# A change to a kernel

A Trainium2 kernel in raw Bass. Each change is traced through the code before it is run; then its result is given, and at the end why.

## The inputs

From the reference program:

~~~python
D_MODEL = 1024
BATCH = 1
SEQ = 256
DEPTH = 1
D_MIX = D_MODEL
HG_WIDTH = D_MIX // 2
HG_DK = 128
HG_DV = 128
HG_HEADS = HG_WIDTH // HG_DV
HG_CHUNK = 64
NSA_WIDTH = D_MIX - HG_WIDTH
NSA_DH = 64
NSA_HEADS = NSA_WIDTH // NSA_DH
NSA_KV_HEADS = 2
NSA_GROUP = NSA_HEADS // NSA_KV_HEADS
CMP_LEN = 32
CMP_STRIDE = 16
SLC_LEN = 64
SLC_TOPK = 16
WIN = 512
Q_BLOCK = 128
PLE_DIM = 256
PEER_HEADS = 8
PEER_NKEYS = 128
PEER_N = PEER_NKEYS * PEER_NKEYS
PEER_DKEY = 256
PEER_TOPK = 16
PEER_TOKEN_BLOCK = 128
EPS = 1e-6
KV_WIDTH = NSA_KV_HEADS * NSA_DH
SPLIT_SIZES = (HG_WIDTH, HG_WIDTH, HG_WIDTH, HG_WIDTH, NSA_WIDTH,
               KV_WIDTH, KV_WIDTH, KV_WIDTH, KV_WIDTH, KV_WIDTH, KV_WIDTH, 3 * NSA_HEADS)
SPLIT_POINTS = tuple(int(v) for v in np.cumsum(SPLIT_SIZES)[:-1])
D_IN = int(sum(SPLIT_SIZES))
DEPTH_2 = 2
GRID_W = 64
CTX_LEN = 256
N_MIXERS = 4
HEAD_DIM = 64
ROPE_THETA = 10000.0
NA_HEADS = 16
NA_WIN_H = 8
NA_WIN_W = 16
GQA_HEADS = 16
SWA_HEADS = 16
def setup_inputs(seed=0):
    out = dict(first_inputs(seed))
    for name, value in second_inputs(seed + 1).items():
        if name != "x":
            out[name + "_2"] = value
    return out
def setup_inputs(seed=0):
    import zlib
    import numpy as np
    out = dict(_drawn_inputs(seed))
    spreads = {}
    factors = {'hg_lb_logits': 5.987,
     'hg_out_norm': 4.235,
     'nsa_q_norm': 3.884,
     'nsa_k_norm': 4.191,
     'cmp_pe': 2.918,
     'nsa_out_norm': 3.095,
     'ffn_norm': 2.823,
     'ple_gate_norm': 8.0,
     'ada_b_2': 3.045,
     'norm_mix_2': 8.0,
     'norm_ffn_2': 8.0,
     'norm_final_2': 2.718,
     'na_rpb_2': 8.0,
     'gqa_q_gain_2': 8.0,
     'gqa_k_gain_2': 8.0}
    for name, (base, spread) in spreads.items():
        noise = np.random.default_rng([zlib.crc32(name.encode()), seed]).standard_normal(out[name].shape)
        drawn = base * np.exp(spread * noise) if base else spread * noise
        out[name] = __import__('jax').numpy.asarray(drawn.astype(out[name].dtype))
    for name, factor in factors.items():
        out[name] = (out[name] * factor).astype(out[name].dtype)
    return out
~~~

## The kernel

This version passes the check below. Parts that the changes do not touch are left out, as marked.

~~~python
from contextlib import ExitStack
import numpy as np
import concourse.bass as bass
from concourse import mybir
F32 = mybir.dt.float32
F32R = mybir.dt.float32r
I32 = mybir.dt.int32
BF16 = mybir.dt.bfloat16
U32 = mybir.dt.uint32
ACT = mybir.ActivationFunctionType
ALU = mybir.AluOpType
AX = mybir.AxisListType
P = 128
D = 1024
C = D // P
# ... lines 16 to 40 left out
TT = T + TC
# ... lines 42 to 115 left out
    def at(self, n):
        return self.base + n
    def advance(self, n):
        self.base += n
def build(nc, dr):
    ctx = ExitStack()
    with ctx:
        def sem(name):
            return ctx.enter_context(nc.semaphore(name))
# ... lines 125 to 139 left out
        eps = ctx.enter_context(nc.sbuf_tensor("eps", [P, 1], F32))
        idle = ctx.enter_context(nc.sbuf_tensor("idle", [P, 1], F32))
        mod = ctx.enter_context(nc.sbuf_tensor("mod", [P, LAYERS, N_MOD * C, 2], F32))
# ... lines 143 to 154 left out
        piece_used, raw_used = sem("piece_used"), sem("raw_used")
        x_loaded = [sem(f"x_loaded{i}") for i in range(C // 2)]
        vec_loaded, kon_loaded, mix_loaded, start_set = sem("vec_loaded"), sem("kon_loaded"), sem("mix_loaded"), sem("start_set")
        act_evacuated = signal("act_evacuated")
# ... lines 159 to 227 left out
        def loads(sp, upto):
            for g in range(next_load[0], min(upto, n_pieces)):
# ... lines 230 to 235 left out
                src, w, _, _ = pieces[g]
                sp.dma_start(raw[:, g % RAW, 0:w], src).then_inc(raw_loaded[g % RAW], 16)
# ... lines 238 to 246 left out
        def split_lo(dve, g):
            _, w, _, n = pieces[g]
            dve.wait_ge(hi_done, n + 1)
            dve.tensor_tensor(wlo[:, n % SPLIT, 0:w], raw[:, g % RAW, 0:w], whi[:, n % SPLIT, 0:w].bitcast(F32),
                              ALU.subtract).then_inc(lo_done, 1)
# ... lines 252 to 257 left out
        class Parted:
            def __init__(self, src, parts, chunks, after=0, loaded=None):
                self.src, self.parts, self.chunks, self.after, self.loaded = src, parts, chunks, after, loaded
                self.parted, self.lead = plain_parted, None
            def buffers(self, own):
                pass
            def act(self, act, before):
                if self.loaded:
                    act.wait_ge(self.loaded, 16)
                for c in range(self.chunks):
                    before(c)
                    act.activation(self.parts[0][:, c, :], self.src[:, c, :], ACT.Copy).then_inc(plain_rounded.h, 1)
            def pe(self, pe):
                pass
            def dve(self, dve, before):
                for c in range(self.chunks):
                    before(c)
                    dve.wait_ge(plain_rounded.h, plain_rounded.at(self.after + c + 1))
                    dve.tensor_tensor(self.parts[1][:, c, :], self.src[:, c, :], self.parts[0][:, c, :].bitcast(F32),
                                      ALU.subtract).then_inc(plain_parted.h, 1)
# ... lines 278 to 280 left out
        class Norm:
            def __init__(self, src, n, gain, shift=None, segs=1, parts=None, dst=None, logs=False, early=False, side=0, lead=None, space=None,
                         passes=None):
                self.src, self.n, self.gain, self.shift, self.segs = src, n, gain, shift, segs
                self.parts, self.x, self.logs, self.early = parts, dst, logs, early
                self.root_done, self.rstd_done, self.scaled, self.rounded, self.parted = norm_signals[side]
                self.lead, self.space = lead, space
                self.passes = passes or [tuple(range(segs))]
                self.bank = 4 if lead else 0
            def buffers(self, own):
                def ob(name, shape):
                    return own.enter_context(nc.sbuf_tensor(numbered(name), shape, F32))
                if self.space is not None:
                    self.root, self.rstd = self.space
                else:
                    self.rstd = ob("rstd", [P, self.n])
                    self.root = self.rstd if self.logs else ob("root", [P, self.n])
                if self.x is None:
# ... lines 299 to 301 left out
            def segment(self, s):
                w = self.n // self.segs
                return slice(s * w, s * w + w)
            def load_table(self, act):
                act.activation(idle[:, :], eps[:, :], ACT.Ln if self.logs else ACT.Sqrt)
            def squares(self, act, a, b, by=dve_evacuated, wide=1):
                for c in range(a, b, wide):
                    act.wait_ge(by.h, by.at(c + wide))
                    act.activation(self.x[:, c:c + wide, :], self.src[:, c:c + wide, :], ACT.Square).then_inc(early_squares.h, wide)
            def pool(self, pool, upto, wide=1):
                x = self.x if wide == 1 else self.x.rearrange("p (c w) t -> p c (w t)", w=wide)
                for c in range(1, upto + 1):
# ... lines 314 to 316 left out
                    pool.tensor_tensor(x[:, 0, :], x[:, 0, :], x[:, c, :], ALU.add).then_inc(folded.h, 1)
# ... lines 318 to 330 left out
            def inverse(self, act):
                act.activation(self.root[:, :], ps[:, self.bank, 0:self.n], ACT.Ln if self.logs else ACT.Sqrt,
                               bias=eps[:, :], scale=1.0 / D).then_inc(self.root_done.h, 1)
                if self.logs:
                    act.wait_ge(self.root_done.h, self.root_done.at(1))
                    act.activation(self.rstd[:, :], self.root[:, :], ACT.Exp, scale=-0.5).then_inc(self.rstd_done.h, 1)
            def round(self, act, a, b, before=None, turn=0):
                for c in range(a, b):
                    if before:
                        before(c)
                    act.wait_ge(self.scaled.h, self.scaled.at(turn * C + c + 1))
                    for s in self.passes[turn]:
                        t = self.segment(s)
                        kind, add = (ACT.Copy, {}) if self.shift is None else (ACT.Identity, {"bias": self.shift(c, s)})
                        ins = act.activation(self.parts[0][:, c, t], self.x[:, c, t], kind, **add)
                    ins.then_inc(self.rounded.h, 1)
            def invert(self, dve):
                if not self.logs:
                    dve.wait_ge(self.root_done.h, self.root_done.at(1))
                    dve.reciprocal(self.rstd[:, :], self.root[:, :]).then_inc(self.rstd_done.h, 1)
                dve.wait_ge(self.rstd_done.h, self.rstd_done.at(1))
# ... lines 352 to 375 stand in the diff
                if not self.early:
                    for i in range(C // 2):
                        act.wait_ge(x_loaded[i], 16)
                        act.activation(self.x[:, 2 * i, :], self.src[:, 2 * i, :], ACT.Square).then_inc(squares_done.h, 1)
                    act.wait_ge(start_set, 2)
                    self.load_table(act)
                    act.wait_ge(sums_done.h, sums_done.at(1))
                self.inverse(act)
                if self.parts:
                    self.round(act, 0, C, before)
            def pe(self, pe):
                if self.early:
# ... lines 388 to 393 left out
            def dve(self, dve, before):
# ... lines 395 to 397 left out
                if not self.early:
                    dve.memset(self.ones[:, :], 1.0).then_inc(start_set, 1)
                    dve.memset(eps[:, :], EPS).then_inc(start_set, 1)
                    for i in range(C // 2):
                        one, two = 2 * i, 2 * i + 1
                        dve.wait_ge(x_loaded[i], 16)
                        dve.tensor_tensor(x[:, two, :], self.src[:, two, :], self.src[:, two, :], ALU.mult).then_inc(dve_squares.h, 1)
                        dve.wait_ge(squares_done.h, squares_done.at(i + 1))
                        dve.wait_ge(dve_squares.h, dve_squares.at(i + 1))
                        dve.tensor_tensor(x[:, two, :], x[:, two, :], x[:, one, :], ALU.add).then_inc(pairs_done.h, 1)
                    dve.wait_ge(vec_loaded, 16)
                self.invert(dve)
                self.scale(dve, 0, C, before)
            def end(self):
                turns = len(self.passes)
                for s, n in ((self.root_done, 1), (self.rstd_done, 1), (self.scaled, turns * C)):
                    s.advance(n)
                if self.lead and self.lead.shifts is not None:
# ... lines 416 to 419 left out
                if self.parts:
                    self.rounded.advance(turns * C)
                    self.parted.advance(turns * C)
        class Lead:
            def __init__(self, first, parts, second, shifts=None, sums_at=3, made=None):
                self.first, self.parts, self.shifts, self.sums_at, self.made = first, parts, shifts, sums_at, made
# ... lines 426 to 429 left out
            def act_shift(self, act):
                if self.shifts is not None:
                    if self.made:
                        act.wait_ge(*self.made)
                    for s in range(self.shifts.shape[2]):
                        ins = act.activation(self.parts[0][:, :, s, T:T + 2], self.shifts[:, :, s:s + 1].broadcast_to([P, C, 2]), ACT.Copy)
                    ins.then_inc(lead_rounded.h, 1)
            def dve_shift(self, dve):
                if self.shifts is not None:
# ... lines 439 to 441 left out
                    for s in range(self.shifts.shape[2]):
                        ins = dve.tensor_tensor(self.parts[1][:, :, s, T:T + 2], self.shifts[:, :, s:s + 1].broadcast_to([P, C, 2]),
                                                self.parts[0][:, :, s, T:T + 2].bitcast(F32), ALU.subtract)
                    ins.then_inc(lead_parted.h, 1)
            def upto(self, c):
                return c + 1 + (self.shifts is not None)
            def act(self, act, norm, a, b, by):
                for c in range(a, b):
                    act.wait_ge(by.h, by.at(c + 1))
                    for s in range(norm.segs):
                        ins = act.activation(self.parts[0][:, c, s, 0:T], norm.src[:, c, norm.segment(s)], ACT.Copy, scale=norm.gain(c, s))
                    ins.then_inc(lead_rounded.h, 1)
            def dve(self, dve, norm, a, b):
                for c in range(a, b):
                    dve.wait_ge(lead_rounded.h, lead_rounded.at(self.upto(c)))
                    for s in range(norm.segs):
                        ins = dve.scalar_tensor_tensor(out=self.parts[1][:, c, s, 0:T], in0=norm.src[:, c, norm.segment(s)], scalar=norm.gain(c, s),
                                                       in1=self.parts[0][:, c, s, 0:T].bitcast(F32), op0=ALU.mult, op1=ALU.subtract)
                    ins.then_inc(lead_parted.h, 1)
            def pe(self, pe, norm, folds):
                n = T if self.shifts is None else T + 2
                for c in range(C):
# ... lines 464 to 469 left out
                    for j in range(2):
                        w = c % 4 * 2 * P + j * P
                        for s in range(norm.segs):
                            mm = products(pe, ps[:, norm.segs * j + s, 0:n], [y[:, at % SPLIT, w:w + P] for y in (whi, wlo)],
                                          [y[:, c, s, 0:n] for y in self.parts], c == 0, c == C - 1)
                    if c % 4 == 3:
                        mm.then_inc(piece_used, 1)
                for c in range(C):
# ... lines 478 to 480 left out
                    pe.wait_ge(norm.parted.h, norm.parted.at(c + 1))
                    for j in range(2):
                        w = c % 4 * 2 * P + j * P
                        place, columns, share = self.second(j)
                        mm = products(pe, place, [y[:, at % SPLIT, w:w + P] for y in (whi, wlo)], [y[:, c, columns] for y in norm.parts],
# ... lines 486 to 498 left out
            def dve_end(self, dve, norm):
# ... lines 500 to 505 left out
                norm.scale(dve, 0, C, lambda c: split_lo(dve, at[c]) if c in at else None)
            def finish(self, dve, norm, j):
                if self.shifts is not None:
# ... lines 509 to 511 left out
                    dve.tensor_tensor(place, place, norm.rstd[:, :].rearrange("p (s t) -> p s t", t=T), ALU.mult).then_inc(lead_scaled.h, 1)
            def out(self, act, norm, j, dst, kind):
                act.wait_ge(lead_scaled.h, lead_scaled.at(2 * j + 2))
                for s, place in enumerate(self.places(norm, j)):
                    ins = act.activation(dst[:, s * T:s * T + T], place, kind, bias=lead_bias[:, j, s:s + 1])
                return ins
            def out_low(self, dve, norm, j, low, high):
                for s, place in enumerate(self.places(norm, j)):
                    t = slice(s * T, s * T + T)
                    ins = dve.scalar_tensor_tensor(out=low[:, t], in0=place, scalar=lead_bias[:, j, s:s + 1], in1=high[:, t].bitcast(F32),
                                                   op0=ALU.add, op1=ALU.subtract)
                return ins
            def end(self):
                n = C + (self.shifts is not None)
# ... lines 526 to 532 left out
        def product_stage(first, x, tiles, before=None, sync=None, then=None, last=None, packed=False, woven=None, banks=None, free=None,
# ... lines 534 to 536 left out
            for n_pc, per, width, jobs in tiles:
                outs = []
                for j in jobs:
                    a_n += j[3] is not None
# ... lines 541 to 565 left out
            with ExitStack() as own, nc.Block() as block:
# ... lines 567 to 576 left out
                def _(pe):
# ... lines 578 to 593 left out
                    for t, (n_pc, per, width, jobs) in enumerate(tiles):
# ... lines 595 to 597 left out
                        if freed(t) >= 0:
                            a_out, d_out = spans[freed(t)][1][-1]
                            if a_out:
                                pe.wait_ge(act_evacuated.h, act_evacuated.at(a_out))
                            if d_out:
                                pe.wait_ge(dve_evacuated.h, dve_evacuated.at(d_out))
                        for w in range(g0, g0 + n_pc - (END if t == LAST else 0)):
                            n, wp = parts_of(w, per, width)
                            pe.wait_ge(lo_done, n + 1)
                            for i in range(per):
                                c = (w - g0) * per + i
                                if before and not lead and t == 0:
                                    pe.wait_ge(before.parted.h, before.parted.at(c + 1))
                                if lead and len(before.passes) > 1 and t == LAST:
                                    pe.wait_ge(before.parted.h, before.parted.at(C + c + 1))
# ... lines 613 to 619 left out
                    if then:
# ... lines 621 to 623 left out
                        if a_out:
                            pe.wait_ge(act_evacuated.h, act_evacuated.at(a_out))
# ... lines 626 to 643 left out
                def _(act):
                    def take_out(t):
# ... lines 646 to 649 left out
                        if lead and t == 0:
                            for j, job in enumerate(tiles[t][3]):
                                if job[3] is not None:
                                    job[3](act, j).then_inc(act_evacuated.h, 1)
                            return
                        act.wait_ge(piece_used, pieces[ids[g0 + tiles[t][0] - 1]][3] + 1)
                        for j, job in enumerate(tiles[t][3]):
                            if job[3] is not None:
                                job[3](act, filled(t, j)).then_inc(act_evacuated.h, 1)
# ... lines 659 to 777 left out
        def parted(high, low, scale=1.0):
            return (lambda act, place: act.activation(high, place, ACT.Copy, scale=scale),
                    lambda dve, place: dve.scalar_tensor_tensor(out=low, in0=place, scalar=scale, in1=high.bitcast(F32), op0=ALU.mult, op1=ALU.subtract))
        def copied(n, dst, scale=None):
# ... lines 782 to 787 left out
        class AdaLot:
# ... lines 789 to 813 left out
            def out_act(self, act):
                a, b = self.a, self.b
                act.wait_ge(ada_turned, b)
                for t in range(a, b):
                    to = mod[:, :, :, :].rearrange("p l j s -> p (l j s)")[:, 32 * t:32 * t + 32].rearrange("p (q j s) -> p q j s", q=4, j=4)
                    got = ps[:, self.banks[2], 32 * (t - a):32 * (t - a) + 32].rearrange("p (j q s) -> p q j s", j=4, q=4)
                    ins = act.activation(to, got, ACT.Copy)
                ins.then_inc(ada_out.h, 1)
        mixer = ctx.enter_context(ExitStack())
        def mb(name, shape):
            return mixer.enter_context(nc.sbuf_tensor(name, shape, F32))
# ... lines 825 to 868 left out
        class Woven:
# ... lines 870 to 955 left out
            def dve(self, dve, w):
# ... lines 957 to 992 left out
                if w == 19:
                    dve.wait_ge(act_evacuated.h, act_evacuated.at(4))
                    dve.wait_ge(oml_done, 1)
                    for h in range(HG_HEADS):
                        ins = dve.tensor_scalar(sig[:, h, :], sig[:, h, :], oml[:, h:h + 1], lb[:, h:h + 1], ALU.mult, ALU.add)
# ... lines 998 to 1051 left out
        with ExitStack() as own, nc.Block() as block:
            def ob(name, shape):
                return own.enter_context(nc.sbuf_tensor(name, shape, F32))
# ... lines 1055 to 1066 left out
            S = ob("S", [P, 3, 512])
# ... lines 1068 to 1212 left out
            def _(dve):
                def hg(i):
# ... lines 1215 to 1223 left out
                    if i in (4, 5):
# ... lines 1225 to 1227 left out
                        for h in range(HG_HEADS):
                            end = n * HG_CHUNK + HG_CHUNK - 1
                            o = slice(h * P, h * P + P)
                            ins = dve.scalar_tensor_tensor(out=S[:, n, o], in0=S[:, n - 1, o], scalar=G[:, h, end:end + 1], in1=ps[:, 6 + n % 2, o],
# ... lines 1232 to 1284 left out
                for i in range(NS + 4):
                    if i < NS:
# ... lines 1287 to 1290 left out
                        for half in range(2):
                            slope = float(2.0 ** (-8.0 * (c + NSA_G * half + 1) / NSA_HEADS))
                            ins = dve.scalar_tensor_tensor(out=sc[:, i % 2, half, :].rearrange("p (a t) -> p a t", a=2),
# ... lines 1294 to 1301 left out
                    if 0 <= i - 1 < NS:
# ... lines 1303 to 1311 left out
                        for half in range(2):
                            ins = dve.tensor_scalar(pr[:, u % 3, half, 0:T], pr[:, u % 3, half, 0:T], coef[:, u % 3, 2 * half:2 * half + 1], None, ALU.mult)
# ... lines 1314 to 1323 left out
            def _(act):
# ... lines 1325 to 1332 left out
                for i in range(NS + 3):
# ... lines 1334 to 1351 left out
                    if 0 <= i - 1 < NS:
                        u = i - 1
                        act.wait_ge(nsa_link, 3 * u + 3)
                        for half in range(2):
                            ins = act.activation(pr[:, u % 3, half, T:2 * T], pr[:, u % 3, half, T:2 * T], ACT.Copy, scale=coef[:, u % 3, 2 * half + 1:2 * half + 2])
# ... lines 1357 to 1379 left out
        keys_right.enter_context(nc.sbuf_tensor("right_spacer", [P, 16], F32, side="right"))
        xH = [keys_right.enter_context(nc.sbuf_tensor(n, [P, C, T], F32R, side="right")) for n in ("xT_hi", "xT_lo")]
        def xs(name, shape):
            return x_space.enter_context(nc.sbuf_tensor(name, shape, F32, side="right"))
# ... lines 1384 to 1389 left out
        product_stage(at_wout, aH, wide_tiles(C, T, add_to_tokens), before=Parted(mixT, aH, C), then=ffn_norm)
        mixer.close()
        peer = ctx.enter_context(ExitStack())
        gbuf = peer.enter_context(nc.sbuf_tensor("gated", [P, PK_KEYS, T], F32))
        keys_space = peer.enter_context(ExitStack())
        def pb(name, shape, dt=F32):
            return keys_space.enter_context(nc.sbuf_tensor(name, shape, dt))
# ... lines 1397 to 1445 left out
        with nc.Block() as block:
# ... lines 1447 to 1503 left out
            def _(act):
# ... lines 1505 to 1509 left out
                def weigh(r):
                    act.wait_ge(hot, r + 1)
                    for q in range(BATCH):
                        t = BATCH * r + q
                        ins = act.activation(ohs[:, r % 2, 1, q, :], ohs[:, r % 2, 1, q, :], ACT.Copy, scale=wT[:, t:t + 1])
                    ins.then_inc(hot_weighted, 1)
                for i in range(GROUPS):
# ... lines 1517 to 1523 left out
                    if e:
                        ins = act.activation(place[:, 0:e], place[:, 0:e], ACT.Gelu_apprx_tanh)
                    if e < T:
                        ins = act.activation(gbuf[:, i, e:T], place[:, e:T], ACT.Gelu_apprx_tanh)
# ... lines 1528 to 1670 left out
        def right(name, shape, dt=F32):
            return tokens.enter_context(nc.sbuf_tensor(name, shape, dt, side="right"))
# ... lines 1673 to 1780 left out
        lead_bias = ctx.enter_context(nc.sbuf_tensor("lead_bias", [P, 2, 2], F32))
        ctx.enter_context(nc.sbuf_tensor("wide_spacer", [P, 112], F32))
# ... lines 1783 to 1789 left out
        def mix_norm(i, parts, made=None):
# ... lines 1791 to 1800 left out
        def lead_space(own, name, segs, spacer=True):
            if spacer:
                own.enter_context(nc.sbuf_tensor(name + "_spacer", [P, 8], F32))
            return [own.enter_context(nc.sbuf_tensor(f"{name}_{n}", [P, C, segs, LEAD_ROW], F32R)) for n in ("hi", "lo")]
        def finish_modulations(dve):
# ... lines 1806 to 1808 left out
            for i in range(LAYERS):
                for g, name, at in ((gs1, "mix2", C), (gs2, "ffn2", 4 * C)):
                    ins = dve.scalar_tensor_tensor(out=g[:, i, :, :], in0=mod[:, i, at:at + C, :], scalar=1.0,
                                                   in1=v(name, i * C, C).unsqueeze(2).broadcast_to([P, C, 2]), op0=ALU.add, op1=ALU.mult)
            ins.then_inc(mod_step, 1)
        with ExitStack() as own:
            def ob(name, shape, dt=F32):
                return own.enter_context(nc.sbuf_tensor(name, shape, dt))
# ... lines 1817 to 1836 left out
            def gated(n):
                def add(dve, place):
# ... lines 1839 to 1856 left out
        def attention(steps, name, on_dve, bias_loaded=None, load_bias=None, scale_of=None):
            N, PER = len(steps), 4
            BLOCKS = N // PER
            with ExitStack() as own, nc.Block() as block:
# ... lines 1861 to 1892 left out
                def _(pe):
# ... lines 1894 to 1906 left out
                    for i in range(N + 3):
                        if i < N:
# ... lines 1909 to 1911 left out
                            passes = ((0, 0), (0, 1), (1, 0))[:2 * len(q[0]) - 1]
# ... lines 1913 to 1967 left out
                                    dve.tensor_copy(pT[:, u % 2, 512 * t:512 * t + 512], ps[:, turn_bank(("turn", u, t)), :]).then_inc(dve_turned_out.h, 1)
# ... lines 1969 to 1999 left out
                def _(act):
                    for i in range(N + 5):
# ... lines 2002 to 2013 left out
                        if i < N:
# ... lines 2015 to 2020 left out
                            for half in range(2):
                                act.activation(pr[:, i % 3, half * 512:half * 512 + nk(i)], scores(i)[:, half, :], ACT.Exp, bias=nm[:, i % 3, half:half + 1],
                                               scale=scale_of(i)[:, half:half + 1] if scale_of else 1.0,
# ... lines 2024 to 2030 left out
        def add_gated(i, n, at, w):
            def go(dve, place):
                for s in range(w // T):
                    o = h2[:, n, s * T:s * T + T]
                    ins = dve.scalar_tensor_tensor(out=o, in0=place[:, s * T:s * T + T], scalar=mod[:, i, at + n, s:s + 1], in1=o, op0=ALU.mult, op1=ALU.add)
                return ins
            return None, go
        class Final(Norm):
# ... lines 2039 to 2047 left out
            def tail_act(self, act):
                self.load_table(act)
                for c in range(C):
                    self.squares(act, c, c + 1, added)
                    if c % 2 == 0:
                        act.activation(self.weighted_of(c), self.src[:, c, :], ACT.Copy, scale=self.gain(c, 0)).then_inc(self.weighted_act.h, 1)
                act.wait_ge(early_sums.h, early_sums.at(1))
                act.activation(self.small[:, 0, :], ps[:, 4:4 + TB, 0], ACT.Sqrt,
                               bias=eps[:, :], scale=1.0 / D).then_inc(self.root_done.h, 1)
                act.wait_ge(self.turned.h, self.turned.at(2))
                act.wait_ge(self.rstd_done.h, self.rstd_done.at(1))
                for half in range(2):
                    o = slice(half * 512, half * 512 + 512)
                    act.activation(self.out[:, o], ps[:, half, :], ACT.Copy, scale=self.small[:, 1, 0:1]).then_inc(self.rows_act.h, 1)
            def tail_dve(self, dve, c):
                if c % 2:
                    dve.wait_ge(added.h, added.at(c + 1))
                    dve.tensor_scalar(self.weighted_of(c), self.src[:, c, :], self.gain(c, 0), None, ALU.mult).then_inc(self.weighted_dve.h, 1)
# ... lines 2066 to 2073 left out
            def turn(self, pe, c):
                done = self.weighted_dve if c % 2 else self.weighted_act
                pe.wait_ge(done.h, done.at(c // 2 + 1))
                for b in range(TB):
                    at = c * T + b * P
                    mm = pe.transpose(ps[:, 2 * b + c // 4, c % 4 * P:c % 4 * P + P], self.weighted[:, at:at + P], k("ident"))
                return mm
            def tail_pe(self, pe, folds):
# ... lines 2082 to 2094 left out
                self.turn(pe, C - 1).then_inc(self.turned.h, 1)
# ... lines 2096 to 2102 left out
        def feed_forward(i, w, norm, then):
            parts = norm.parts
# ... lines 2105 to 2107 left out
            with ExitStack() as own, nc.Block() as block:
                if w == T:
                    own.enter_context(nc.sbuf_tensor("hid_spacer", [P, 8], F32))
# ... lines 2111 to 2124 left out
                def _(pe):
# ... lines 2126 to 2129 left out
                    for half in range(2):
                        if half == 1:
                            pe.wait_ge(act_evacuated.h, act_evacuated.at(2))
# ... lines 2133 to 2140 left out
                    for t in range(2, TILES):
                        pe.wait_ge(act_evacuated.h, act_evacuated.at(4 * (t - 2) + 4))
                        pe.wait_ge(dve_evacuated.h, dve_evacuated.at(4 * (t - 2) + 4))
                        for g in range(g1 + 4 * t, g1 + 4 * t + 4):
                            wp = weights(g)
                            for c in (2 * (g - g1 - 4 * t), 2 * (g - g1 - 4 * t) + 1):
                                for j in range(4):
                                    at = c % 2 * 512 + j * P
                                    mm = products(pe, bank(t, j), [y[:, at:at + P] for y in wp], [y[:, c, :] for y in parts], c == 0, c == C - 1)
                            mm.then_inc(piece_used, 1)
                    order = [*ODD, *EVEN] if TILES % 2 else [*EVEN, *ODD]
                    for f in range(FC - 2):
                        wp = weights(g2 + f)
                        for n in order:
                            if f == 0 and n in (order[0], order[4]):
                                t = TILES - 2 if n == order[0] else TILES - 1
                                pe.wait_ge(act_evacuated.h, act_evacuated.at(4 * t + 2))
# ... lines 2158 to 2178 left out
                def _(act):
                    def take_out(t):
                        act.wait_ge(piece_used, pieces[g1 + 4 * t + 3][3] + 1)
                        for j in range(2):
                            if t == 0:
                                lead.out(act, norm, j, tmp[:, j, :], ACT.Silu).then_inc(act_evacuated.h, 1)
                            else:
                                act.activation(tmp[:, (2 * t + j) % 4, :], bank(t, j), ACT.Silu).then_inc(act_evacuated.h, 1)
                        for j in range(2):
                            act.wait_ge(dve_evacuated.h, dve_evacuated.at(4 * t + j + 1))
                            act.activation(hid[0][:, 2 * t + j, :], tmp[:, (2 * t + j) % 4, :], ACT.Copy).then_inc(act_evacuated.h, 1)
# ... lines 2190 to 2208 left out
                def _(dve):
                    def take_out(t):
                        dve.wait_ge(piece_used, pieces[g1 + 4 * t + 3][3] + 1)
                        for j in range(2):
                            x = tmp[:, (2 * t + j) % 4, :]
                            dve.wait_ge(act_evacuated.h, act_evacuated.at(4 * t + j + 1))
                            dve.tensor_tensor(x, bank(t, 2 + j), x, ALU.mult).then_inc(dve_evacuated.h, 1)
                        for j in range(2):
                            f = 2 * t + j
                            dve.wait_ge(act_evacuated.h, act_evacuated.at(4 * t + j + 3))
                            dve.tensor_tensor(hid[1][:, f, :], tmp[:, f % 4, :], hid[0][:, f, :].bitcast(F32), ALU.subtract).then_inc(dve_evacuated.h, 1)
# ... lines 2220 to 2248 left out
            for sig, n in ((act_evacuated, 4 * TILES), (dve_evacuated, 4 * TILES), (added, C), (column_done, C - 1)):
# ... lines 2250 to 2253 left out
        with ExitStack() as own:
            def ob(name, shape):
                return own.enter_context(nc.sbuf_tensor(name, shape, F32))
# ... lines 2257 to 2267 left out
            product_stage(at_qkv[0], x2H,
                          split_tiles(C, TT, lead_key, lambda n: parted(*(x[:, n, :] for x in kH)))
                          + wide_tiles(C, TT, lambda n: parted(*(x[:, n, :] for x in qH), DH ** -0.5))
# ... lines 2271 to 2288 left out
        mix1_norm = feed_forward(0, TT, ffn0_norm, in_hid)
        with ExitStack() as own:
            def ob(name, shape):
                return own.enter_context(nc.sbuf_tensor(name, shape, F32))
# ... lines 2293 to 2295 left out
            rope_loaded = sem("rope_loaded")
            gq_squared, gq_sum, gq_log, gq_rstd, gq_normed = (sem(n) for n in ("gq_squared", "gq_sum", "gq_log", "gq_rstd", "gq_normed"))
            swap_done, cos_done, rope_step = (sem(n) for n in ("swap_done", "cos_done", "rope_step"))
            groups = [(kT[:, c, :], kT[:, c:c + 1, 0:T], "gqa_k") for c in range(2)]
            groups += [(qT[:, c:c + 2, :].rearrange("p c t -> p (c t)"), qT[:, c:c + 2, :], "gqa_q") for c in range(0, C, 2)]
            sq, rstd, rot, cosine = (ob(n, [P, w, 512]) for n, w in (("gqa_squares", 6), ("gqa_rstd", 2), ("rot", 2), ("cosine", 2)))
            swap_q, row_log, row_rstd = ob("swap_q", [P, P]), ob("row_log", [P, TB * HEADS]), ob("row_rstd", [P, TB * HEADS])
            ORDER = (2, 3, 0, 1, 4, 5)
            rows_summed, rows_logged, gained = again(hg_scored, TB), again(hg_turned, TB), again(hg_copied, TB)
            def load_rope(sp):
                sp.dma_start(rope[:, :, :].rearrange("p a t -> p (a t)"), dr["rope_consts"][:, 0:2 * T]).then_inc(rope_loaded, 16)
                sp.dma_start(swap[:, :], dr["rope_consts"][:, 2 * T:]).then_inc(rope_loaded, 16)
            def columns(x, n):
# ... lines 2309 to 2315 stand in the diff
                        pe.wait_ge(act_evacuated.h, act_evacuated.at(2))
# ... lines 2317 to 2332 stand in the diff
                    pe.wait_ge(gained.h, gained.at(1))
                    if n < 2:
                        pe.wait_ge(gq_normed, n + 1)
                    else:
                        pe.wait_ge(act_evacuated.h, act_evacuated.at(n + 1))
                    if m >= 2:
                        pe.wait_ge(rope_step, 2 * m - 3)
                    pe.matmul(columns(ps[:, 2:4, :], n), (swap if n < 2 else swap_q)[:, :], groups[n][1], start=True, stop=True).then_inc(swap_done, 1)
# ... lines 2341 to 2350 stand in the diff
                    if w == 11:
                        act.wait_ge(rows_summed.h, rows_summed.at(1))
                        act.activation(row_log[:, :], ps[:, 0, 0:TB * HEADS], ACT.Ln, bias=eps[:, :], scale=1.0 / DH).then_inc(rows_logged.h, 1)
                        act.wait_ge(rows_logged.h, rows_logged.at(1))
                        act.activation(row_rstd[:, :], row_log[:, :], ACT.Exp, scale=-0.5)
                def dve(self, dve, w):
# ... lines 2357 to 2375 stand in the diff
                        dve.wait_ge(rope_step, 2 * m - 2)
                        dve.wait_ge(gq_normed, n + 1)
                        dve.tensor_tensor(columns(cosine, n), groups[n][1], table(0, n), ALU.mult).then_inc(cos_done, 1)
                    else:
                        dve.wait_ge(act_evacuated.h, act_evacuated.at(n + 1))
                        if m >= 2:
                            dve.wait_ge(rope_step, 2 * m - 2)
                        dve.scalar_tensor_tensor(out=columns(cosine, n), in0=groups[n][1], scalar=v("gqa_q"), in1=table(0, n), op0=ALU.mult,
                                                 op1=ALU.mult).then_inc(cos_done, 1)
                def turn(self, dve, n):
                    m = ORDER.index(n)
                    dve.wait_ge(swap_done, m + 1)
                    dve.tensor_tensor(columns(rot, n), columns(ps[:, 2:4, :], n), table(1, n), ALU.mult).then_inc(rope_step, 1)
                    dve.wait_ge(rope_step, 2 * m + 1)
                    dve.wait_ge(cos_done, m + 1)
                    dve.tensor_tensor(groups[n][1], columns(rot, n), columns(cosine, n), ALU.add).then_inc(rope_step, 1)
# ... lines 2392 to 2398 left out
            def lead_keys(n):
                def go(act, j):
                    mix1_norm.lead.out(act, mix1_norm, j, sq[:, n, :], ACT.Square).then_inc(gq_squared, 1)
                    return mix1_norm.lead.out(act, mix1_norm, j, groups[n][0], ACT.Identity)
# ... lines 2403 to 2405 left out
            product_stage(at_qkv[1], x2H, [
# ... lines 2407 to 2410 left out
                (2, 4, 256, [first("tall", slice(0, 256), 0), ("tall", slice(0, 256), P, lambda act, place: act.activation(two_blocks(0), place, ACT.Copy), None),
                             first("tall", slice(0, 256), 2 * P), ("tall", slice(0, 256), 3 * P, None, lambda dve, place: dve.tensor_copy(two_blocks(2), place))])],
                          before=mix1_norm, sync=load_rope, packed=True, woven=Rope(), banks=[0, 4, 5, 6, 4], free={2: -1, 3: -1, 4: 2})
# ... lines 2414 to 2510 left out
~~~

## The check

Each version is built for the chip and then run in the instruction-level simulator with its race detector on. The run must end, and the outputs must be finite and agree with the reference within bounds. A version can fail by a data race, a semaphore race, a deadlock, NaN or inf, wrong values, a read of memory that it has not written, or a refusal by the build. The simulator fills memory that was never written with NaN and refuses most reads of bytes that still belong to an earlier tile.

## Change 1, to the kernel above

~~~diff
--- before.py
+++ after.py
@@ -352,24 +352,28 @@
             def scale(self, dve, a, b, before=None, turn=0):
                 for c in range(a, b + 1):
                     if c < b:
-                        for s in self.passes[turn]:
-                            t = self.segment(s)
-                            ins = dve.scalar_tensor_tensor(out=self.x[:, c, t], in0=self.src[:, c, t], scalar=self.gain(c, s), in1=self.rstd[:, t],
-                                                           op0=ALU.mult, op1=ALU.mult)
-                        ins.then_inc(self.scaled.h, 1)
+                        self.scale_chunk(dve, c, turn)
                     if self.parts and c > a:
                         if before:
                             before(c - 1)
-                        dve.wait_ge(self.rounded.h, self.rounded.at(turn * C + c))
-                        for s in self.passes[turn]:
-                            t = self.segment(s)
-                            low, high = self.parts[1][:, c - 1, t], self.parts[0][:, c - 1, t].bitcast(F32)
-                            if self.shift is None:
-                                ins = dve.tensor_tensor(low, self.x[:, c - 1, t], high, ALU.subtract)
-                            else:
-                                ins = dve.scalar_tensor_tensor(out=low, in0=self.x[:, c - 1, t], scalar=self.shift(c - 1, s), in1=high,
-                                                               op0=ALU.add, op1=ALU.subtract)
-                        ins.then_inc(self.parted.h, 1)
+                        self.low_chunk(dve, c - 1, turn)
+            def scale_chunk(self, dve, c, turn):
+                for s in self.passes[turn]:
+                    t = self.segment(s)
+                    ins = dve.scalar_tensor_tensor(out=self.x[:, c, t], in0=self.src[:, c, t], scalar=self.gain(c, s), in1=self.rstd[:, t],
+                                                   op0=ALU.mult, op1=ALU.mult)
+                ins.then_inc(self.scaled.h, 1)
+            def low_chunk(self, dve, c, turn):
+                dve.wait_ge(self.rounded.h, self.rounded.at(turn * C + c + 1))
+                for s in self.passes[turn]:
+                    t = self.segment(s)
+                    low, high = self.parts[1][:, c, t], self.parts[0][:, c, t].bitcast(F32)
+                    if self.shift is None:
+                        ins = dve.tensor_tensor(low, self.x[:, c, t], high, ALU.subtract)
+                    else:
+                        ins = dve.scalar_tensor_tensor(out=low, in0=self.x[:, c, t], scalar=self.shift(c, s), in1=high,
+                                                       op0=ALU.add, op1=ALU.subtract)
+                ins.then_inc(self.parted.h, 1)
             def act(self, act, before):
                 if self.lead:
                     return
@@ -2309,7 +2313,7 @@
                 return x[:, ORDER.index(n) % 2, 0:groups[n][1].shape[1] * T].rearrange("p (c t) -> p c t", t=T)
             def table(j, n):
                 return rope[:, j:j + 1, :].broadcast_to([P, groups[n][1].shape[1], T])
-            CONTEXT_AT = {5: (0,), 6: (1, 2), 7: (3, 4), 8: (5, 6), 9: (7,)}
+            CONTEXT_AT = {5: (0, 1), 6: (2, 3), 7: (4, 5), 8: (6, 7)}
             class Rope:
                 def pe(self, pe, w):
                     if w == 5:
@@ -2317,16 +2321,19 @@
                         for n in range(2):
                             pe.wait_ge(gq_squared, n + 1)
                             pe.matmul(ps[:, n, :], k("ones64"), sq[:, n, :], start=True, stop=True).then_inc(gq_sum, 1)
-                    for n in {6: (2,), 8: (3,), 9: (0, 1), 10: (4, 5)}.get(w, ()):
+                    for n in {8: (2,), 9: (3,), 10: (0, 1)}.get(w, ()):
                         self.swapped(pe, n)
                     if w == 10:
                         pe.wait_ge(gq_log, 1)
+                        pe.wait_ge(act_evacuated.h, act_evacuated.at(6))
                         for b in range(TB):
                             for c in range(C):
                                 at = 2 * (C * b + c)
                                 mm = pe.matmul(ps[:, 0, at:at + 2], sq[:, 2 + c // 2, c % 2 * T + b * P:c % 2 * T + b * P + P],
                                                k("ones64", 0, P).rearrange("p (h n) -> p h n", h=2)[:, :, 0], start=True, stop=True)
                         mm.then_inc(rows_summed.h, 1)
+                        self.swapped(pe, 4)
+                        self.swapped(pe, 5)
                 def swapped(self, pe, n):
                     m = ORDER.index(n)
                     pe.wait_ge(rope_loaded, 32)
@@ -2341,10 +2348,13 @@
                 def act(self, act, w):
                     if w in CONTEXT_AT:
                         mix1_norm.round(act, CONTEXT_AT[w][0], CONTEXT_AT[w][-1] + 1, turn=1)
-                    if w == 7:
+                    if w == 5:
+                        act.activation(idle[:, :], eps[:, :], ACT.Ln)
+                    if w == 9:
                         for n in range(2):
                             act.wait_ge(gq_sum, n + 1)
                             act.activation(rstd[:, n, :], ps[:, n, :], ACT.Ln, bias=eps[:, :], scale=1.0 / DH).then_inc(gq_log, 1)
+                    if w == 10:
                         for n in range(2):
                             act.wait_ge(gq_log, n + 1)
                             act.activation(rstd[:, n, :], rstd[:, n, :], ACT.Exp, scale=-0.5).then_inc(gq_rstd, 1)
@@ -2357,19 +2367,28 @@
                     if w == 5:
                         dve.wait_ge(rope_loaded, 32)
                         dve.tensor_scalar(swap_q[:, :], swap[:, :], v("gqa_q"), None, ALU.mult).then_inc(gained.h, 1)
-                    if w in CONTEXT_AT:
-                        mix1_norm.scale(dve, CONTEXT_AT[w][0], CONTEXT_AT[w][-1] + 1, turn=1)
-                    if w == 8:
+                    for c in CONTEXT_AT.get(w, ()):
+                        mix1_norm.low_chunk(dve, c, 1)
+                    for c in CONTEXT_AT.get(w + 1, ()):
+                        mix1_norm.scale_chunk(dve, c, 1)
+                    if w == 9:
+                        self.kept(dve, 2)
+                        self.turn(dve, 2)
+                        self.kept(dve, 3)
+                    if w == 10:
+                        self.turn(dve, 3)
                         for n in range(2):
                             dve.wait_ge(gq_rstd, n + 1)
                             dve.scalar_tensor_tensor(out=groups[n][0], in0=groups[n][0], scalar=v("gqa_k"), in1=rstd[:, n, :], op0=ALU.mult, op1=ALU.mult).then_inc(gq_normed, 1)
-                    for n in {7: (2,), 9: (3,), 10: (0, 1)}.get(w, ()):
-                        self.turn(dve, n)
-                    for n in {6: (2,), 8: (3,), 9: (0, 1), 11: (4, 5)}.get(w, ()):
-                        self.kept(dve, n)
+                        self.kept(dve, 0)
+                        self.kept(dve, 1)
                     if w == 11:
-                        self.turn(dve, 4)
-                        self.turn(dve, 5)
+                        for n in (0, 1):
+                            self.turn(dve, n)
+                        for n in (4, 5):
+                            self.kept(dve, n)
+                        for n in (4, 5):
+                            self.turn(dve, n)
                 def kept(self, dve, n):
                     m = ORDER.index(n)
                     if n < 2:
~~~

### Trace

1. The diff, hunk by hunk.
 - Norm: `scale` is split into `scale_chunk` (writes `x`, increments `scaled`) and `low_chunk` (waits `rounded`, writes `parts[1]`, increments `parted`).
 - `CONTEXT_AT` becomes `{5:(0,1), 6:(2,3), 7:(4,5), 8:(6,7)}`; it was spread over steps 5 to 9.
 - Rope.pe: swaps of groups 2, 3, (0,1) move to w = 8, 9, 10; 4 and 5 follow the row sums in w = 10; a new wait `act_evacuated.at(6)` precedes the row sums.
 - Rope.act: an Ln table touch on `idle` at w = 5; Ln of `rstd` at w = 9; Exp at w = 10.
 - Rope.dve: low at w, scale for w+1; `kept` and `turn` regrouped over w = 9, 10, 11.

2. The split of `scale`. The old loop ran scale c, then low c-1 with wait `rounded.at(turn*C + c)`. With c-1 renamed c, `low_chunk` waits `rounded.at(turn*C + c + 1)`, the same value. Operands match. Whole-range callers (`scale(dve, 0, C, before)`) keep scale 0, scale 1, low 0, and so on. This closes as identical.

3. Scale coverage in Rope.dve. `CONTEXT_AT.get(w + 1, ())` gives w=4: 0,1; w=5: 2,3; w=6: 4,5; w=7: 6,7; w=8: none. Lows are w=5: 0,1; 6: 2,3; 7: 4,5; 8: 6,7. Does dve get called with w=4? The hook's call site is left out. The passing Rope uses w from 5 to 11 only; Woven's printed use is w == 19. The product stage runs `range(g0, g0 + n_pc ...)` over pieces, and `banks=[0, 4, 5, 6, 4]` gives five tiles. The hook starting at 5 in the old code is explained by the PE body at w == 5, which needs `act_evacuated.at(2)`, the lead's outputs. Nothing printed restricts the hook to w >= 5; a hook taking every w with `if w == 5` tests fits a call for every piece.

4. If w=4 is called, are the operands ready? `scale_chunk(c, 1)` reads `src`, gain and `rstd`, and writes `x[:, c, t]` for the segments of `passes[1]`. `rstd` is waited for by `invert`, in the lead's `dve_end`, ahead of the pass-0 `norm.scale(dve, 0, C, ...)`. If `dve_end` ran after the w=4 hook, `rstd` would be unready and the `scaled` count would be shared out of turn. The lead takes eight chunks with four to a piece (`if c % 4 == 3: mm.then_inc(piece_used, 1)`), so its first loop uses two pieces and its second, on `norm.parted`, two more: pieces 0 to 3. `dve_end` splits pieces `at[c]` inside the scale, which puts it at those pieces. Piece 4 is then the first ordinary piece after the lead, so w=4 is plausibly a valid hook with `rstd` ready. The old w=5 scale, of chunk 0, therefore moves one piece earlier, after `dve_end`.

5. Same-engine order on VectorE. Pass 1 writes other segments of `x` than pass 0 and reads `rstd`, for which `invert` waits `rstd_done.at(1)` on the DVE queue. At w=5, low 0 waits `rounded.at(C+1)`; ACT rounds 0,1 at w=5 after `scaled.at(C+1)` and `scaled.at(C+2)`, which were issued at w=4. No wait cycle: scale precedes low by one hook. ACT at w=5 can need nothing from DVE's w=5 low. At w=8 the lows of 6,7 need ACT rounds at w=8, needing scales at w=7. Closed.

6. PE's last tile. It waits `before.parted.at(C + c + 1)` when `t == LAST`. The final tile has `(2, 4, 256, ...)`: two pieces with four chunks each. With five tiles, the last piece indexes lie near the end; the swaps at w=10 and rows at w=10 with dve w=11 last suggest last tile pieces 10 and 11 or thereabouts. Parted reaches 2C by w=8, earlier than the old w=9. This moves in the safe direction.

7. Order of the swap counters. `ORDER = (2, 3, 0, 1, 4, 5)`. PE swaps: w=8: 2 (m=0); w=9: 3 (m=1); w=10: 0,1 (m=2,3), then rows, then 4,5 (m=4,5). The order matches. `swapped` for m >= 2 waits `rope_step >= 2m-3`: m=2 needs 1 (turn 2's rot, w=9 on DVE); m=3 needs 3 (turn 3's rot, w=10); m=4 needs 5 (turn 0's rot, w=11); m=5 needs 7 (turn 1's rot, w=11). The swap banks 2 and 3 alternate by m % 2, as `columns` uses `ORDER.index(n) % 2`.

8. Does PE at w=10 waiting on DVE at w=11 form a cycle? PE hook w=10 now blocks in `swapped(4)` until DVE issues turn(0)'s rot at w=11. Old PE w=10 also had 4,5, but turns 0,1 were at DVE w=10, so this is new. DVE reaches w=11 after its own w=10 and `split_lo` for piece 11. That split waits `hi_done`, from ACT, whose hook at w=10 matters, and through it on buffer frees. `split_lo` writes `wlo[:, n % SPLIT]`, and the reuse wait is `piece_used` of piece n-SPLIT, which PE increments after that piece's matmuls. If PE's hook w=10 stands before piece 10's matmuls, that split needs only pieces up to 11-SPLIT used; SPLIT >= 2 makes that piece 9 or earlier. So with SPLIT of two or more, and split of piece 11 before the hook, no cycle. SPLIT's value is left out, but `n % SPLIT` likely means two buffers or more.

9. ACT at w=11 waits `rows_summed.at(1)`, produced by PE w=10 before `swapped(4)`. ACT w=11 then does not wait on the swaps. DVE w=11 order: turn 0, turn 1, kept 4, 5, turn 4, 5. `turn(0)` waits `swap_done >= 3` (PE w=10, before the rows) and `cos_done >= 3` (kept 0, DVE w=10). No row result is needed there. PE's row wait `act_evacuated.at(6)` needs ACT's sixth evacuation. Count of ACT outputs: lead keys 2, then q groups; `swapped(n)` waits `act_evacuated.at(n + 1)`, so group 2 needs 3, group 3 needs 4, 4 needs 5, 5 needs 6. Group 5 at the old w=10 already needed 6 before PE proceeded. So the sixth evacuation is met before PE's w=10 ends in passing code, and the squares read by the row sums (`sq[:, 2 + c // 2]`, up to sq 5) are thereby ordered.

10. Does the sixth evacuation depend on something later on ACT? ACT's w=10 hook now waits `gq_rstd` predecessors `gq_log`, ACT's own, from w=9. ACT's w=9 waits `gq_sum` 1 and 2, issued by PE at w=5. Closed. PE's bank reuse: row sums overwrite bank 0, read by ACT's Ln of `ps[:, 0, :]`. `pe.wait_ge(gq_log, 1)` covers it; `gq_log` 1 is the n=0 read, and n=1 reads bank 1. Could PE at w=10 stall with `gq_log` only from ACT w=9? ACT w=9 precedes its w=10. Closed. Does PE write into banks 0 and 1 between w=5 and w=9? `banks=[0, 4, 5, 6, 4]` puts later tiles at 4, 5, 6, 4; packed jobs of 256 columns pair up in a bank. The passing version also held banks 0 and 1 until ACT w=7; only w=7 to w=9 is new, and row sums in bank 0 came at w=10, so nothing is known to use bank 1 there.

11. DVE cos buffers. `kept(2)` (m=0), `turn(2)`, `kept(3)` (m=1) at w=9; `turn(3)`, normalise 0,1, `kept(0)`, `kept(1)` at w=10. `kept(0)` waits `rope_step >= 2`, and `kept(1)` waits `>= 4`: turn 2 and turn 3 finished, both issued before. At w=11 `kept(4)` waits 6 and `kept(5)` waits 8, after turns 0 and 1. `turn(4)` waits `swap_done >= 5`; PE's swap 4 needed step 5. All ordered. `rot` slot m%2: turn 0 writes `rot[0]` after turn 2's add; `kept(0)` waited for step 2 on the same queue. Turn 1's rot after turn 3's add: waited by `kept(1)`. Turns 4 and 5 are covered by `kept` 4 and 5.

12. Key normalisation at w=10 on DVE waits `gq_rstd`, from ACT w=10; PE's `swapped(0)` waits `gq_normed >= 1`. Cycle? ACT w=10 depends on `gq_log` only. DVE at `turn(3)` waits `swap_done >= 2`, PE w=9. PE w=9 swap 3 waits `act_evacuated.at(4)`. At old w=8 that wait was already satisfied, and the new step is later. Group 2's `kept` needs `act_evacuated.at(3)`, likewise earlier in the old. Closed.

13. `turn` overwrites the raw group in place: `turn(2)` writes `groups[2][1]` after `swap_done >= 1` and `cos_done >= 1`. Row sums read `sq`, not `qT`. Final row scaling by `row_rstd` lies outside the diff. Closed.

14. Ln touch at w=5 on ACT: writes `idle`, reads `eps`, both [P,1] SBUF and legal. `eps` was written long before. Does a preceding ACT write to `idle` race? `load_table` writes the same `idle` on ACT, but the last such write before w=5 stands in an earlier `nc.Block()`. The Trainium skill says tables are per set; Ln and Exp correctness is not affected by loads.

15. Weighing. These three semaphores are monotone and single-producer: `scaled` by DVE, `rounded` by ACT, `swap_done` by PE. The end counts `turns * C` still hold if w=4 is a live hook. The remaining danger is that unseen call, and PE's w=10 wait on DVE w=11. The latter closes by `swapped(0)` and the row sums preceding `swapped(4)`, with DVE needing no later PE work. The forecast is a pass, the riskiest new access being `scale_chunk` at w=4, closed by `invert`'s `dve.wait_ge(self.rstd_done.h, self.rstd_done.at(1))` if the hook stands after `dve_end`.

Verdict before the run: it passes the check (chance of passing: 70 in 100).

### Result

The version passed the check. It also gave the right result on a Trainium2 chip.

## Why change 1 passed

A near version failed with a data race:

~~~text
RaceCondition: Single-core race (core 0)
READ(gqa_squares) without proper synchronization with prior op WRITE(gqa_squares) which is Activation instruction #1599, but this READ is only synchronized with Activation instructions through #1597.
Prior Instruction I-21362 : ACT Activation wait:S[piece_used]>=426 out=[dt.float32@gqa_squares_set+2048:[[3072, 128], [1, 512]]] in=[dt.float32@ps_set+3072:[[4096, 128], [1, 512]], 0, 1, 0] func=ActivationFunctionType.Square  update:S[gq_squared]++1
[cut]
~~~

From that version to this one:

~~~diff
--- before.py
+++ after.py
@@ -2326,4 +2326,5 @@
                     if w == 10:
                         pe.wait_ge(gq_log, 1)
+                        pe.wait_ge(act_evacuated.h, act_evacuated.at(6))
                         for b in range(TB):
                             for c in range(C):
@@ -2380,5 +2381,4 @@
                             dve.wait_ge(gq_rstd, n + 1)
                             dve.scalar_tensor_tensor(out=groups[n][0], in0=groups[n][0], scalar=v("gqa_k"), in1=rstd[:, n, :], op0=ALU.mult, op1=ALU.mult).then_inc(gq_normed, 1)
-                    if w == 10:
                         self.kept(dve, 0)
                         self.kept(dve, 1)
~~~

The place most easily broken is the row sums in `Rope.pe` at w == 10, which read `sq[:, 2 + c // 2]`, that is `sq` entries 2 to 5. In the kernel before the change, w == 10 ran `swapped` for 4 and 5 before the sums. Their `pe.wait_ge(act_evacuated.h, act_evacuated.at(n + 1))` gave counts 5 and 6, so the queue had already waited for the q evacuations. The change moves those two swaps behind the sums, leaving `swapped` for 3 as the highest such wait before them, at count 4.

The line that keeps it right is `pe.wait_ge(act_evacuated.h, act_evacuated.at(6))` ahead of the loop. The near version lacks that line; the other line that differs, a second `if w == 10:` inside the vector queue's `w == 10` block, changes nothing. Its message names a Square writing `gqa_squares_set+2048` with 512 columns in rows of 3072, hence entry 4, from `ps_set+3072`, bank 6 in rows of 4096. The unordered read reaches only #1597, short of #1599. The reader is cut from the message; it is likely a row-sum matmul.

The rule, from the message and the code: a reader needs a wait that covers the Square itself; `gq_log` does not.

The trace in hindsight. The forecast was right. Step 9 decided it: it cited the `act_evacuated.at(6)` wait and tied it to the squares up to `sq` 5. It credited the sixth evacuation being met "before PE's w=10 ends", which does not by itself order the sums, and did not note that the moved swaps leave the new wait as the only guard for `sq` entries 4 and 5. Step 15 then ranked `scale_chunk` at w=4 as riskiest; the near run points to the row sums.

Steps 3 and 4 rested on a guessed hook call; step 8 on an unprinted `SPLIT` and reuse wait; step 10 on unseen bank use. The pass settles the doubts over the w=4 call, and over a cycle between the tensor queue at w == 10 and the vector queue at w == 11.

To carry over. When a change moves work behind a reader on the same queue, list the waits that travelled with it and check that the reader still has one covering every buffer entry it reads.
